# A change to a kernel

A Trainium2 kernel in Tile for eight cores. Each change is traced through the code before it is run; then its result is given, and at the end why.

## The inputs

From the reference program:

~~~python
D_MODEL = 2048
BATCH = 1
SEQ = 256
DEPTH = 1
HEAD_DIM = 128
N_HEADS_A = D_MODEL // (2 * HEAD_DIM)
N_KV_A = 2
N_HEADS_B = D_MODEL // (2 * HEAD_DIM)
N_KV_B = 2
N_HEADS = N_HEADS_A + N_HEADS_B
MIX_WIDTH = N_HEADS * HEAD_DIM
IDX_HEADS = 16
IDX_DIM = 64
TOPK_MAX = 256
WINDOW = 128
Q_BLOCK = 128
D_FF = 11 * D_MODEL // 4
CONV_WIDTH = 3
N_MOD = 6
EPS = 1e-6
NEG = -1e30
IN_WIDTH = (N_HEADS_A * HEAD_DIM + 2 * N_KV_A * HEAD_DIM + IDX_HEADS * IDX_DIM + IDX_DIM + IDX_HEADS
            + N_HEADS_B * HEAD_DIM + 2 * N_KV_B * HEAD_DIM)
kernel_name = "hymba_dsa_swa_sink_alibi_convffn_adaln"
_drawn_inputs = setup_float32
def setup_float32(seed: int = 0) -> dict:
    key = jax.random.key(0)
    ks = jax.random.split(key, 16)
    f32 = jnp.float32
    D = D_MODEL
    nrm = lambda k, shape, s: jax.random.normal(k, shape, f32) * s
    return {
        "x": nrm(ks[0], (BATCH, SEQ, D), 1.0),
        "c": nrm(ks[1], (BATCH, D), 1.0),
        "w_ada": nrm(ks[2], (DEPTH, D, N_MOD * D), 0.5 * D ** -0.5),
        "b_ada": nrm(ks[3], (DEPTH, N_MOD * D), 0.02),
        "g_mix": 1.0 + nrm(ks[4], (DEPTH, D), 0.02),
        "w_in": nrm(ks[5], (DEPTH, D, IN_WIDTH), D ** -0.5),
        "sinks": nrm(ks[6], (DEPTH, N_HEADS_B), 1.0),
        "w_o": nrm(ks[7], (DEPTH, MIX_WIDTH, D), MIX_WIDTH ** -0.5),
        "g_ffn": 1.0 + nrm(ks[8], (DEPTH, D), 0.02),
        "w_gate": nrm(ks[9], (DEPTH, D, D_FF), D ** -0.5),
        "w_up": nrm(ks[10], (DEPTH, D, D_FF), D ** -0.5),
        "conv_w": nrm(ks[11], (DEPTH, CONV_WIDTH, D_FF), CONV_WIDTH ** -0.5),
        "conv_b": nrm(ks[12], (DEPTH, D_FF), 0.02),
        "w_down": nrm(ks[13], (DEPTH, D_FF, D), D_FF ** -0.5),
        "g_final": 1.0 + nrm(ks[14], (D,), 0.02),
    }
def setup_float32(seed=0):
    import zlib
    import numpy as np
    out = dict(_drawn_inputs(seed))
    spreads = {}
    factors = {'g_mix': 3.582, 'sinks': 8.372, 'g_ffn': 8.0, 'conv_b': 23.875, 'g_final': 7.625}
    for name, (base, spread) in spreads.items():
        noise = np.random.default_rng([zlib.crc32(name.encode()), seed]).standard_normal(out[name].shape)
        drawn = base * np.exp(spread * noise) if base else spread * noise
        out[name] = __import__('jax').numpy.asarray(drawn.astype(out[name].dtype))
    for name, factor in factors.items():
        out[name] = (out[name] * factor).astype(out[name].dtype)
    return out
def setup_inputs():
    return {k: jnp.asarray(v).astype(jnp.bfloat16) for k, v in setup_float32(0).items()}
~~~

## The kernel

This version passes the check below.

~~~python
import ml_dtypes
import numpy as np
from concourse import mybir
import concourse.bass as bass
BF = mybir.dt.bfloat16
F32 = mybir.dt.float32
ALU = mybir.AluOpType
ACT = mybir.ActivationFunctionType
AX = mybir.AxisListType
ET = mybir.EngineType
CO = ("core_a", "core_b", "hbm")
GROUPS = [list(range(8))]
D = 2048
NEG = -1e30
EPS = 1e-6
PICKED = -3e38
QS = 128.0 ** -0.5
def input_shard_spec():
    return {
        "x": (None, CO, None),
        "w_gate": (None, None, CO),
        "w_up": (None, None, CO),
        "w_o": (None, None, CO),
    }
def _tables():
    bf = ml_dtypes.bfloat16
    slopes = (2.0 ** (-8.0 * np.arange(1, 17, dtype=np.float32) / 16)).astype(np.float32)
    sl = [slopes[0::2], slopes[1::2]]
    p = np.arange(128)
    ca = np.zeros((128, 160), np.float32)
    ca[:, :128] = np.eye(128)
    ca[p, 128 + p % 32] = 1.0
    cb = np.zeros((46, 512), np.float32)
    def parts(s):
        for row in range(3):
            part = s.astype(bf).astype(np.float32)
            yield row, part
            s = s - part
    for br in range(2):
        for g in range(2):
            o = (br * 2 + g) * 128
            cb[p % 32, o + p] = 1.0
            s = sl[br][g * 4 + p // 32]
            for row, part in parts(s):
                cb[40 + row, o + p] = part
            for row, part in parts(s * (p % 32)):
                cb[43 + row, o + p] = part
            cb[32 + g * 4 + p // 32, o + p] = 1.0
    per = np.zeros((8, 38, 2, 258), np.float32)
    j = np.arange(256)
    for r in range(8):
        t = 32 * r + np.arange(32)
        dist = t[:, None] - j[None, :]
        per[r, :32, 0, :256] = np.where(dist >= 0, 0.0, NEG)
        per[r, :32, 1, :256] = np.where((dist >= 0) & (dist < 128), 0.0, NEG)
        per[r, 32:35, :, :256] = j
        per[r, 32:35, 1, 256] = 32 * r
        per[r, 35:38, 1, 256] = 1.0
    par = np.zeros((8, 64, 2), np.float32)
    for r in range(8):
        par[r, :, r % 2] = 1.0
    return ca.astype(bf), cb.astype(bf), per.reshape(8, 38, 516).astype(bf), par
def kernel(tc, ins, outs):
    with tc.manual_schedule(engines={ET.PE, ET.Activation, ET.DVE, ET.SP}):
        _body(tc, ins, outs)
def _body(tc, ins, outs):
    nc = tc.nc
    out = outs[0][0]
    ca_np, cb_np, per_np, par_np = _tables()
    ca_d = nc.inline_tensor(ca_np, name="tabca")
    cb_d = nc.inline_tensor(cb_np, name="tabcb")
    per_d = nc.inline_tensor(per_np, name="tabcore")
    par_d = nc.inline_tensor(par_np, name="tabpar")
    apid = nc.scalar.partition_id()
    vpid = nc.vector.partition_id()
    gpid = nc.gpsimd.partition_id()
    AG = ("repeat", "R p f -> S p R f")
    A2A = ("rearrange", "R p S f -> S p R f")
    def opened(n, shared):
        return tc.collective(replica_groups=GROUPS, shared_outs=shared, sems=n)
    def send(cc, sem, o, i, kind):
        inc = cc.remote_dma_broadcast_einops(o, i, remote_sem=sem, **{kind[0]: kind[1]})
        return inc, cc.last_trigger
    def after(inst, deps):
        for d in deps:
            tc.add_manual_dep(inst.ins, d.ins.name, mybir.DependencyInfo(mybir.DependencyClass.Sync, mybir.DependencyReason.DATA), reason="load order")
    def ld(o, i, deps=()):
        inst = nc.sync.dma_start(out=o, in_=i)
        after(inst, deps)
        return inst
    with (
        tc.sbuf_pool(name="w", bufs=1) as wp,
        tc.sbuf_pool(name="sb", bufs=1) as sb,
        tc.psum_pool(name="ps", bufs=8) as pp,
    ):
        def ps(dt=F32):
            n = 512 if dt == F32 else 1024
            return pp.tile([128, n], dt, name="ps", tag="ps")
        def pre_table(func):
            nc.scalar.activation(out=junk[:], in_=one[:], func=func)
        def warm(n, src=None):
            p = ps()
            for _ in range(n):
                nc.tensor.matmul(p[:, 0:512], lhsT=ca[:, 0:128], rhs=wkv[:, 0:4, :] if src is None else src, start=True, stop=True)
        one = sb.tile([128, 1], F32, name="one")
        nc.vector.memset(one[:], 1.0)
        epst = sb.tile([128, 1], F32, name="epst")
        nc.vector.memset(epst[:], EPS)
        junk = sb.tile([128, 1], F32, name="junk")
        moda = sb.tile([128, 8, 3], F32, name="moda")
        shia = sb.tile([128, 8, 2], F32, name="shia")
        xTt = sb.tile([128, 16, 292], BF, name="xTt", tag="h", bufs=3)
        xTa = xTt[:].rearrange("p k c -> p (k c)")[:, 0:4096].rearrange("p (r k t) -> p r k t", r=8, k=16)
        xTav = xTa.rearrange("p r k t -> p r (k t)")
        qia = sb.tile([128, 8, 2, 32], BF, name="qia")
        qiav = qia[:].rearrange("p s h t -> p s (h t)")
        kxa = sb.tile([128, 8, 2, 32], BF, name="kxa")
        kxav = kxa[:].rearrange("p r e t -> p r (e t)")
        kva = sb.tile([128, 8, 256], BF, name="kva")
        qa = sb.tile([128, 8, 2, 32], BF, name="qa")
        qav = qa[:].rearrange("p s h t -> p s (h t)")
        oall = [sb.tile([128, 8, 256], BF, name=f"oa{br}") for br in range(2)]
        ya = [sb.tile([128, 8, 258], BF, name=f"ya{j}", tag="y4", bufs=2) for j in range(2)]
        sa = sb.tile([128, 8, 2], F32, name="sa")
        kr = sb.tile([80, 8, 33], F32, name="kr")
        col1 = opened(13, [moda[:], shia[:], xTav, kr[:], qiav, kxav, kva[:], qav, oall[0][:], oall[1][:], ya[0][:], ya[1][:], sa[:]])
        cc1 = col1.__enter__()
        free = list(cc1.sems)
        def post(o, i, kind):
            sem = free.pop(0)
            inc, trig = send(cc1, sem, o, i, kind)
            return sem, inc, o
        def arrive(*posts):
            for sem, inc, o in posts:
                cc1.wait_inc(sem, inc, acquire=[o])
        ca = sb.tile([128, 160], BF, name="ca")
        ld(ca[:], ca_d[:, :])
        cin = sb.tile([128, 16], BF, name="cin")
        ld(cin[:], ins["c"][0].rearrange("(p k) -> p k", k=16))
        x32t = wp.tile([128, 16, 256], BF, name="x32", tag="wa", bufs=4)
        x32 = x32t[0:32].rearrange("p k c -> p (k c)")[:, 0:2048]
        ld(x32, ins["x"][0])
        pid = nc.sync.partition_id()
        pre_table(ACT.Exp)
        rows = sb.tile([14, 128], BF, name="rows")
        nc.scalar.dma_start(
            out=rows[0:12, :],
            in_=ins["b_ada"][0].rearrange("(m r j p) -> m r j p", m=6, r=8, j=2)[:, bass.ds(apid, 1), :, :],
        )
        nc.scalar.dma_start(out=rows[12:14, :], in_=ins["g_mix"][0][bass.ds(apid * 256, 256)].rearrange("(j p) -> j p", j=2))
        wada = ins["w_ada"][0].rearrange("(p k) (m n) -> p k m n", k=16, m=6)
        wa = {}
        def load_ada(m, deps=(), hs=(0, 1)):
            if 0 in hs:
                wa[m] = wp.tile([128, 16, 256], BF, name=f"wa{m}", tag="wa", bufs=4)
            for h in hs:
                ld(wa[m][:, h * 8:h * 8 + 8, :], wada[:, h * 8:h * 8 + 8, m, bass.ds(pid * 256, 256)], deps if h == hs[0] else ())
        load_ada(1)
        win = ins["w_in"][0].rearrange("(k p) n -> p k n", p=128)
        wkr = wp.tile([128, 2, 80], BF, name="wkr")
        ld(wkr[:], win[:, bass.ds(pid * 2, 2), 2560:2640])
        load_ada(0)
        wqi = wp.tile([128, 16, 128], BF, name="wqi", tag="wqi")
        def load_qi(k0, k1, deps=()):
            ld(wqi[:, k0:k1, :], win[:, k0:k1, bass.ds(pid * 128 + 1536, 128)], deps)
        load_qi(0, 8)
        per = sb.tile([46, 2, 258], BF, name="per")
        nc.vector.memset(per[32:46], 0.0)
        onesf = sb.tile([128, 128], F32, name="onesf")
        nc.vector.memset(onesf[:], 1.0)
        onesb = sb.tile([128, 128], BF, name="onesb")
        nc.vector.memset(onesb[:], 1.0)
        ones = onesb[:, 0:1]
        ident = ca[:, 0:128]
        px0 = ps(BF)
        for k in range(16):
            nc.tensor.transpose(px0[:, k * 32:k * 32 + 32], x32[:, k * 128:k * 128 + 128], ident[0:32, 0:32])
        xs = sb.tile([128, 16, 32], BF, name="xs")
        nc.vector.tensor_copy(xs[:].rearrange("p k t -> p (k t)"), px0[:, 0:512])
        ce = sb.tile([128, 16], F32, name="ce")
        nc.scalar.activation(out=ce[:], in_=cin[:], func=ACT.Exp, scale=-1.0)
        nc.vector.tensor_scalar(out=ce[:], in0=ce[:], scalar1=1.0, scalar2=None, op0=ALU.add)
        nc.vector.reciprocal(out=ce[:], in_=ce[:])
        nc.vector.tensor_tensor(out=ce[:], in0=cin[:], in1=ce[:], op=ALU.mult)
        sc = sb.tile([128, 16, 2], BF, name="sc")
        nc.vector.tensor_copy(sc[:, :, 0], ce[:])
        nc.vector.tensor_tensor(out=sc[:, :, 1], in0=ce[:], in1=sc[:, :, 0], op=ALU.subtract)
        pre_table(ACT.Sqrt)
        vec = sb.tile([128, 18], F32, name="vec")
        identf = sb.tile([128, 128], F32, name="identf")
        self32 = sb.tile([128, 32], F32, name="self32")
        def ada_mm(m, hs=(0, 1), p=None):
            p = ps() if p is None else p
            for h in hs:
                for j in range(2):
                    for k in range(h * 8, h * 8 + 8):
                        nc.tensor.matmul(p[:, 2 * j:2 * j + 2], lhsT=wa[m][:, k, j * 128:j * 128 + 128], rhs=sc[:, k, :],
                                         start=(h + j + k == 0), stop=(k == 15), skip_group_check=True)
            return p
        def ada_out(p, m, dst, gain=None):
            q = sb.tile([128, 2, 2], F32, name="adq", bufs=2)
            nc.vector.tensor_copy(q[:].rearrange("p j c -> p (j c)"), p[:, 0:4])
            nc.vector.tensor_tensor(out=q[:, :, 0], in0=q[:, :, 0], in1=q[:, :, 1], op=ALU.add)
            last = nc.vector.tensor_tensor(out=(dst if gain is None else q[:, :, 1]), in0=q[:, :, 0], in1=vec[:, 2 * m:2 * m + 2], op=ALU.add)
            if gain is not None:
                last = nc.vector.scalar_tensor_tensor(out=dst, in0=q[:, :, 1], scalar=1.0, in1=vec[:, gain:gain + 2], op0=ALU.add, op1=ALU.mult)
            return last
        def ada(m, dst, gain=None):
            return ada_out(ada_mm(m), m, dst, gain)
        mod2 = sb.tile([128, 2], F32, name="mod2")
        WW = sb.tile([128, 16, 292], BF, name="WW", tag="h", bufs=3)
        mod = sb.tile([128, 3], F32, name="mod")
        nc.vector.memset(mod[:, 2:3], 0.0)
        nc.scalar.activation(out=WW[0:32].rearrange("p k c -> p (k c)")[:, 0:2048], in_=x32, func=ACT.Square, accum_out=mod[0:32, 2:3])
        p1 = ada_mm(1)
        pv = ps(BF)
        nc.tensor.transpose(pv[:, 0:14], rows[:], ident[0:14, 0:14])
        nc.vector.tensor_copy(vec[:, 0:14], pv[:, 0:14])
        lastm = ada_out(p1, 1, mod[:, 0:2], gain=12)
        pmod = post(moda[:], mod[:], AG)
        px = post(xTav, xs[:].rearrange("p k t -> p (k t)"), AG)
        nc.vector.tensor_copy(identf[:], ident)
        nc.vector.tensor_copy(self32[:], ca[:, 128:160])
        load_qi(8, 12, [lastm])
        load_qi(12, 16)
        wkv = wp.tile([128, 16, 128], BF, name="wkv")
        def load_kv(h, deps=()):
            ld(wkv[:, h * 8:h * 8 + 8, :], win[:, h * 8:h * 8 + 8, bass.ds(pid * 128 + (pid // 4) * 2128 + 1024, 128)], deps)
        load_kv(0)
        perv = per_d[:, :, :].rearrange("r p (b j) -> r p b j", b=2)[bass.ds(pid, 1)].rearrange("r p b j -> (r p) b j")
        ld(per[0:32], perv[0:32])
        ld(per[40:46], perv[32:38])
        ld(per[32:40, 1, 256:257], ins["sinks"][0].rearrange("(h o) -> h o", o=1))
        gfr = sb.tile([128, 256], BF, name="gfr")
        ld(gfr[:], ins["g_final"][bass.ds(pid * 256, 256)].partition_broadcast(128))
        par = sb.tile([64, 2], F32, name="par")
        ld(par[:], par_d[:, :, :][bass.ds(pid, 1)].rearrange("r p c -> (r p) c"))
        cb = sb.tile([46, 512], BF, name="cb")
        ld(cb[:], cb_d[:, :])
        wks = sb.tile([128, 2, 2, 80], BF, name="wks")
        for j in range(2):
            nc.scalar.activation(out=wks[:, 0, j, :], in_=wkr[:, j, :], func=ACT.Copy, scale=mod[:, j:j + 1])
            nc.vector.scalar_tensor_tensor(out=wks[:, 1, j, :], in0=wkr[:, j, :], scalar=mod[:, j:j + 1], in1=wks[:, 0, j, :], op0=ALU.mult, op1=ALU.subtract)
        p0 = ada_mm(0)
        lastm0 = ada_out(p0, 0, mod2[:])
        psh = post(shia[:], mod2[:], AG)
        sho = sb.tile([128, 2, 2], BF, name="sho")
        nc.vector.tensor_copy(sho[:, :, 0], mod2[:])
        nc.vector.tensor_tensor(out=sho[:, :, 1], in0=mod2[:], in1=sho[:, :, 0], op=ALU.subtract)
        warm(8, wa[1][:, 0:2, :])
        arrive(pmod)
        acol = moda[:, :, 0:2]
        def asc(k):
            return moda[:, k // 2, k % 2:k % 2 + 1]
        Wh, Wl = WW[:, :, 0:128], WW[:, :, 128:256]
        def whi(k):
            nc.scalar.activation(out=Wh[:, k, :], in_=wqi[:, k, :], func=ACT.Copy, scale=asc(k))
        def wlo(k):
            nc.vector.scalar_tensor_tensor(out=Wl[:, k, :], in0=wqi[:, k, :], scalar=asc(k), in1=Wh[:, k, :], op0=ALU.mult, op1=ALU.subtract)
        hT = sb.tile([128, 16, 292], BF, name="hT", tag="h", bufs=3)
        ALL = slice(0, 257)
        def hk(k, eng):
            o = hT[:, k, 0:256].rearrange("p (r t) -> p r t", r=8)
            if eng is nc.scalar:
                nc.scalar.activation(out=o, in_=xTa[:, :, k, :], func=ACT.Copy, scale=asc(k))
            else:
                eng.tensor_scalar(out=o, in0=xTa[:, :, k, :], scalar1=asc(k), scalar2=None, op0=ALU.mult)
        pqi = ps()
        def mqi(k):
            for e, part in enumerate((Wh, Wl)):
                nc.tensor.matmul(pqi[:, 0:256], lhsT=part[:, k, :], rhs=xTa[:, :, k, :], start=(k == 0 and e == 0), stop=(k == 15 and e == 1))
        rs8 = sb.tile([32, 8], F32, name="rs8")
        nc.scalar.activation(out=rs8[:], in_=moda[0:32, :, 2:3].rearrange("p r o -> p (r o)"), func=ACT.Sqrt, scale=1.0 / D, bias=epst[0:32, :])
        nc.vector.reciprocal(out=rs8[:], in_=rs8[:])
        dss = sb.tile([32, 8, 32], F32, name="dss", tag="dss")
        nc.vector.tensor_tensor(out=dss[:], in0=self32[0:32].unsqueeze(1).broadcast_to([32, 8, 32]), in1=rs8[:].unsqueeze(2).broadcast_to([32, 8, 32]), op=ALU.mult)
        rstd_b = sb.tile([128, 256], F32, name="rstd_b")
        for k in range(8):
            whi(k)
            wlo(k)
        arrive(px)
        for k in (7, 8):
            hk(k, nc.gpsimd)
        for k in (0, 1, 2):
            hk(k, nc.scalar)
        xTo = sb.tile([128, 2, 8, 1, 32], BF, name="xTo")
        for j in range(2):
            nc.vector.tensor_copy(xTo[:, j], xTa[:, :, bass.ds(vpid * 2 + j, 1), :])
        for k in (3, 4, 5, 6):
            hk(k, nc.vector)
        for k in range(4):
            mqi(k)
        pki = ps()
        for j in range(2):
            for e in range(2):
                nc.tensor.matmul(pki[0:80, 0:256], lhsT=wks[:, e, j, :], rhs=xTo[:, j].rearrange("p r o t -> p (r o t)"), start=(j + e == 0), stop=(j + e == 2), skip_group_check=True)
        for j in range(2):
            nc.tensor.matmul(pki[0:80, 256:258], lhsT=wkr[:, j, :], rhs=sho[:, j, :], start=False, stop=(j == 1), skip_group_check=True)
        pss = ps()
        nc.tensor.matmul(pss[:, 0:256], lhsT=onesf[0:32, :], rhs=dss[:].rearrange("p r t -> p (r t)"), start=True, stop=True)
        for k in range(4, 8):
            mqi(k)
        for k in range(8, 10):
            whi(k)
            wlo(k)
        pks = sb.tile([80, 8, 33], F32, name="pks")
        nc.scalar.copy(out=pks[:, :, 1:33], in_=pki[0:80, 0:256].rearrange("p (s t) -> p s t", s=8))
        nc.scalar.copy(out=rstd_b[:], in_=pss[:, 0:256])
        lastpk = nc.vector.tensor_reduce(out=pks[:, :, 0], in_=pki[0:80, 256:258].unsqueeze(1).broadcast_to([80, 8, 2]), axis=AX.X, op=ALU.add)
        pkr = post(kr[:], pks[:], A2A)
        load_kv(1, [lastpk])
        wq = wp.tile([128, 16, 256], BF, name="wq", tag="wq")
        def load_q(h, deps=()):
            ld(wq[:, h * 8:h * 8 + 8, :], win[:, h * 8:h * 8 + 8, bass.ds(pid * 256 + (pid // 4) * 1616, 256)], deps)
        load_q(0)
        load_q(1)
        for k in (9, 10, 11, 12, 13):
            hk(k, nc.gpsimd)
        arrive(psh)
        shc = sb.tile([128, 16, 2], BF, name="shc")
        shf = shia[:].rearrange("p r j -> p (r j)")
        nc.vector.tensor_copy(shc[:, :, 0], shf)
        nc.vector.tensor_tensor(out=shc[:, :, 1], in0=shf, in1=shc[:, :, 0], op=ALU.subtract)
        nc.vector.tensor_copy(hT[:, :, 256], shf)
        pb = ps()
        def mpb(ks):
            for k in ks:
                nc.tensor.matmul(pb[:, 0:2], lhsT=wqi[:, k, :], rhs=shc[:, k, :], start=(k == 0), stop=(k == 15))
        mqi(8)
        mqi(9)
        mpb(range(12))
        for k in range(10, 16):
            whi(k)
            wlo(k)
            mqi(k)
            if k == 12:
                mpb(range(12, 16))
        for k in (14, 15):
            hk(k, nc.scalar)
        qi = sb.tile([128, 256], F32, name="prj", bufs=3)
        c = sb.tile([128, 1], F32, name="bw", bufs=4)
        arrive(pkr)
        kc = sb.tile([80, 33], F32, name="kc")
        nc.vector.tensor_reduce(out=c[:], in_=pb[:, 0:2], axis=AX.X, op=ALU.add)
        nc.vector.tensor_reduce(out=kc[:], in_=kr[:].rearrange("p r c -> p c r"), axis=AX.X, op=ALU.add)
        nc.vector.tensor_tensor(out=kc[:, 1:33], in0=kc[:, 1:33], in1=rstd_b[0:80, bass.ds(vpid * 32, 32)], op=ALU.mult)
        nc.vector.tensor_tensor(out=qi[:], in0=pqi[:, 0:256], in1=rstd_b[:], op=ALU.mult)
        qis = sb.tile([128, 8, 2, 32], BF, name="qis")
        q3 = qi[:].rearrange("p (s t) -> p s t", s=8)
        half = [slice(0, 64), slice(64, 128)]
        kx = sb.tile([128, 2, 32], BF, name="kx")
        for h in range(2):
            nc.scalar.activation(out=kx[half[h], 0, :], in_=kc[0:64, 1:33], func=ACT.Identity, bias=kc[0:64, 0:1])
        nc.scalar.activation(out=qis[half[0], :, 0, :], in_=q3[half[0]], func=ACT.Identity, bias=c[half[0], :])
        pre_table(ACT.Exp)
        nc.vector.tensor_scalar(out=qis[half[1], :, 1, :], in0=q3[half[1]], scalar1=c[half[1], :], scalar2=None, op0=ALU.add)
        for h in range(2):
            nc.vector.scalar_tensor_tensor(out=kx[half[h], 1, :], in0=kc[0:64, 1:33], scalar=kc[0:64, 0:1], in1=kx[half[h], 0, :], op0=ALU.add, op1=ALU.subtract)
        pkx = post(kxav, kx[:].rearrange("p e t -> p (e t)"), AG)
        for h in (1, 0):
            hp, lp = half[h], half[1 - h]
            lastq = nc.vector.scalar_tensor_tensor(out=qis[lp, :, h, :], in0=q3[hp], scalar=c[hp, :], in1=qis[hp, :, h, :], op0=ALU.add, op1=ALU.subtract)
        pqia = post(qiav, qis[:].rearrange("p s h t -> p s (h t)"), A2A)
        rowsb = sb.tile([4, 128], BF, name="rowsb")
        ld(rowsb[0:2, :], ins["g_ffn"][0].rearrange("(r j p) -> r j p", r=8, j=2)[bass.ds(pid, 1)].rearrange("r j p -> (r j) p"))
        ld(rowsb[2:4, :], ins["g_final"].rearrange("(r j p) -> r j p", r=8, j=2)[bass.ds(pid, 1)].rearrange("r j p -> (r j) p"))
        cvr = sb.tile([4, 704], BF, name="cvr")
        ld(cvr[0:3, :], ins["conv_w"][0][:, bass.ds(pid * 704, 704)])
        ld(cvr[3:4, :], ins["conv_b"][:, bass.ds(pid * 704, 704)])
        wgu = wp.tile([128, 16, 1408], BF, name="wgu")
        wgv = ins["w_gate"][0].rearrange("(k p) n -> p k n", p=128)
        wuv = ins["w_up"][0].rearrange("(k p) n -> p k n", p=128)
        def load_gu(lo, hi, src, slo, deps=(), hs=(0, 1), n=8):
            for h in hs:
                ld(wgu[:, h * n:h * n + n, lo:hi], src[:, h * n:h * n + n, slo:slo + hi - lo], deps if h == hs[0] else ())
        wown = sb.tile([80, 2, 32], BF, name="wown")
        wsrc = kc[64:80, 1:33]
        nc.vector.tensor_scalar(out=wown[64:80, 0, :], in0=wsrc, scalar1=kc[64:80, 0:1], scalar2=None, op0=ALU.add)
        nc.vector.scalar_tensor_tensor(out=wown[64:80, 1, :], in0=wsrc, scalar=kc[64:80, 0:1], in1=wown[64:80, 0, :], op0=ALU.add, op1=ALU.subtract)
        pkv = ps()
        def kvmm(ks):
            for k in ks:
                nc.tensor.matmul(pkv[:, 0:257], lhsT=wkv[:, k, :], rhs=hT[:, k, ALL], start=(k == 0), stop=(k == 15))
        pqh = [ps(), ps()]
        def qmm(h, ks):
            for k in ks:
                nc.tensor.matmul(pqh[h][:, 0:257], lhsT=wq[:, k, h * 128:h * 128 + 128], rhs=hT[:, k, ALL], start=(k == 0), stop=(k == 15))
        kvmm(range(16))
        pw = ps()
        for e in range(2):
            nc.tensor.matmul(pw[0:32, 0:16], lhsT=wown[64:80, e, :], rhs=ca[64:80, 64:80], start=(e == 0), stop=(e == 1))
        def finq(p, scale=QS):
            raw = sb.tile([128, 258], F32, name="gs", bufs=2)
            nc.scalar.activation(out=raw[:, 0:257], in_=p[:, 0:257], func=ACT.Copy, scale=scale)
            nc.gpsimd.tensor_tensor(out=raw[:, 0:256], in0=raw[:, 0:256], in1=rstd_b[:], op=ALU.mult)
            return raw[:, 256:257], raw[:, 0:256]
        kvs = sb.tile([128, 256], BF, name="kvs")
        fc, fv = finq(pkv, 1.0)
        qmm(0, range(6))
        arrive(pkx, pqia)
        wsel = sb.tile([128, 4], F32, name="wsel")
        for h in range(4):
            nc.vector.tensor_copy(wsel[h * 32:h * 32 + 32, :], pw[0:32, 0:16].rearrange("p (c h) -> p c h", h=4)[:, :, h])
        selw = sb.tile([128, 2, 32], F32, name="selw")
        for c4 in range(2):
            nc.vector.tensor_scalar(out=selw[:, c4, :], in0=self32[:], scalar1=wsel[:, 2 + c4:3 + c4], scalar2=None, op0=ALU.mult)
        psc = ps()
        nc.tensor.matmul(psc[0:32, 0:256], lhsT=ca[0:32, 0:32], rhs=per[0:32, 0, 0:256], start=True, stop=False)
        sps = []
        for c4 in range(4):
            p = ps()
            qv = qia[:, 2 * c4:2 * c4 + 2, :, :]
            for e in range(2):
                nc.tensor.matmul(p[:, 0:256], lhsT=qv, rhs=kxa[:, :, e, :], start=(e == 0), stop=(e == 1))
            sps.append(p)
        rw = [sb.tile([128, 256], F32, name="rw", bufs=4) for _ in range(4)]
        nc.vector.tensor_scalar(out=rw[0][:], in0=sps[0][:, 0:256], scalar1=0.0, scalar2=wsel[:, 0:1], op0=ALU.max, op1=ALU.mult)
        for c4 in (1, 2, 3):
            nc.scalar.activation(out=rw[c4][:], in_=sps[c4][:, 0:256], func=ACT.Relu)
        lastkv = nc.scalar.activation(out=kvs[:], in_=fv, func=ACT.Identity, bias=fc)
        pkva = post(kva[:], kvs[:], AG)
        load_ada(2, [lastq])
        wo = wp.tile([128, 16, 256], BF, name="wo", tag="wo")
        wov = ins["w_o"][0].rearrange("(k p) n -> p k n", p=128)
        ld(wo[:, 8:16, :], wov[:, 8:16, :])
        load_ada(4, [lastkv], (0,))
        load_ada(4, (), (1,))
        nc.vector.scalar_tensor_tensor(out=rw[0][:], in0=rw[1][:], scalar=wsel[:, 1:2], in1=rw[0][:], op0=ALU.mult, op1=ALU.add)
        qmm(0, range(6, 11))
        nc.tensor.matmul(psc[0:32, 0:256], lhsT=selw[:, 0, :], rhs=rw[2][:], start=False, stop=False)
        nc.tensor.matmul(psc[0:32, 0:256], lhsT=self32[:], rhs=rw[0][:], start=False, stop=False)
        nc.tensor.matmul(psc[0:32, 0:256], lhsT=selw[:, 1, :], rhs=rw[3][:], start=False, stop=True)
        qmm(0, range(11, 16))
        qmm(1, range(16))
        work = sb.tile([32, 256], F32, name="work")
        m8 = sb.tile([32, 8, 8], F32, name="m8")
        def topk(rounds):
            for r in rounds:
                cur = psc[0:32, 0:256] if r == 0 else work[:]
                nc.vector.max(out=m8[:, r, :], in_=cur)
                nc.vector.match_replace(out=work[:], in_to_replace=m8[:, r, :], in_values=cur, imm_value=PICKED)
        qs = sb.tile([128, 8, 2, 32], BF, name="qs")
        def qfin(h, c, qf):
            return nc.scalar.activation(out=qs[:, :, h, :], in_=qf.rearrange("p (s t) -> p s t", s=8), func=ACT.Identity, bias=c)
        f0 = finq(pqh[0])
        qfin(0, *f0)
        f1 = finq(pqh[1])
        lastqq = qfin(1, *f1)
        arrive(pkva, post(qav, qs[:].rearrange("p s h t -> p s (h t)"), A2A))
        ld(wo[:, 0:8, :], wov[:, 0:8, :], [lastqq])
        load_ada(3)
        def load_g0(k0, k1, deps=()):
            ld(wgu[:, k0:k1, 0:256], wgv[:, k0:k1, 0:256], deps)
        load_g0(0, 2)
        mv = sb.tile([128, 8], F32, name="mv")
        topk(range(0, 4))
        xT = sb.tile([128, 2, 256], F32, name="xT", tag="xT")
        for j in range(2):
            nc.scalar.copy(out=xT[:, j].rearrange("p (r o t) -> p r o t", r=8, o=1), in_=xTa[:, :, bass.ds(apid * 2 + j, 1), :])
        osend, lg, P, PT, nms, dens, pts = {}, {}, {}, {}, {}, {}, {}
        for br in range(2):
            osend[br] = sb.tile([128, 8, 32], BF, name=f"os{br}")
        ON = [(br, g) for br in (1, 0) for g in range(2)]
        mb = sb.tile([32, 256], BF, name="mb")
        def logits(br, g):
            R0 = br * 4 + g * 2
            nc.tensor.matmul(lg[br, g][:, 0:256], lhsT=qa[:, R0:R0 + 2, :, :], rhs=kva[:, br * 4 + g, :], start=False, stop=(br == 1), skip_group_check=True)
        def lconst(br, g):
            lg[br, g] = ps()[:, 0:256 + br]
            o = (br * 2 + g) * 128
            nc.tensor.matmul(lg[br, g], lhsT=cb[0:46, o:o + 128], rhs=per[0:46, br, 0:256 + br], start=True, stop=False, skip_group_check=True)
        def picked(g):
            nc.tensor.matmul(lg[0, g][:, 0:256], lhsT=cb[0:32, g * 128:g * 128 + 128], rhs=mb[:], start=False, stop=True, skip_group_check=True)
        def rowmax(br, g):
            nm = nms[br, g] = sb.tile([128, 1], F32, name="nm", bufs=4)
            nc.vector.tensor_reduce(out=nm[:], in_=lg[br, g], axis=AX.X, op=ALU.max, negate=True)
        def exps(br, g):
            P[br, g] = sb.tile([128, 258], BF, name="P", bufs=4)
            den = dens[br, g] = sb.tile([128, 1], F32, name="den", bufs=4)
            nc.scalar.activation(out=P[br, g][:, 0:256 + br], in_=lg[br, g], func=ACT.Exp, bias=nms[br, g][:], accum_out=den[:])
        def scalep(br, g):
            nc.vector.reciprocal(out=dens[br, g][:], in_=dens[br, g][:])
            nc.vector.tensor_scalar(out=P[br, g][:, 0:256], in0=P[br, g][:, 0:256], scalar1=dens[br, g][:], scalar2=None, op0=ALU.mult)
        def turn(br, g):
            pts[br, g] = ps(BF)
            for i in range(2):
                nc.tensor.transpose(pts[br, g][:, i * 128:i * 128 + 128], P[br, g][:, i * 128:i * 128 + 128], ident)
        def ptcopy(br, g, act):
            PT[br, g] = sb.tile([128, 2, 128], BF, name="PT", bufs=4)
            o, i = PT[br, g][:].rearrange("p i c -> p (i c)"), pts[br, g][:, 0:256]
            if act:
                nc.scalar.copy(out=o, in_=i)
            else:
                nc.vector.tensor_copy(o, i)
        def values(br, g, act):
            po = ps()
            for i in range(2):
                nc.tensor.matmul(po[:, 0:128], lhsT=vn[:, br, g, i, :], rhs=PT[br, g][:, i, :], start=(i == 0), stop=(i == 1))
            o, i = osend[br][:, g * 4:g * 4 + 4, :].rearrange("p h t -> p (h t)"), po[:, 0:128]
            return nc.scalar.copy(out=o, in_=i) if act else nc.vector.tensor_copy(o, i)
        vn = sb.tile([128, 2, 2, 2, 128], BF, name="vn")
        for br in (1, 0):
            p = ps(BF)
            for g in range(2):
                for i in range(2):
                    o = (g * 2 + i) * 128
                    nc.tensor.transpose(p[:, o:o + 128], kva[:, br * 4 + 2 + g, i * 128:i * 128 + 128], ident)
            nc.scalar.copy(out=vn[:, br].rearrange("p g i d -> p (g i d)"), in_=p[:, 0:512])
        pvb = ps(BF)
        nc.tensor.transpose(pvb[:, 0:4], rowsb[:], ident[0:4, 0:4])
        nc.scalar.copy(out=vec[:, 14:18], in_=pvb[:, 0:4])
        for br, g in ON:
            lconst(br, g)
        warm(4)
        for br, g in ON:
            logits(br, g)
        p2a = ada_mm(2)
        cvt = sb.tile([128, 6, 5], F32, name="cvt")
        pc = ps(BF)
        for f in range(6):
            w = 128 if f < 5 else 64
            nc.tensor.transpose(pc[0:w, f * 4:f * 4 + 4], cvr[:, f * 128:f * 128 + w], ident[0:4, 0:4])
        topk(range(4, 7))
        rowmax(1, 0)
        cur7 = work[:]
        nc.vector.max(out=m8[:, 7, :], in_=cur7)
        rowmax(1, 1)
        nc.vector.match_replace(out=work[:], in_to_replace=m8[:, 7, :], in_values=cur7, imm_value=PICKED)
        exps(1, 0)
        exps(1, 1)
        nc.scalar.copy(out=cvt[:, 0:5, 0:4], in_=pc[:, 0:20].rearrange("p (f c) -> p f c", c=4))
        nc.scalar.copy(out=cvt[0:64, 5, 0:4], in_=pc[0:64, 20:24])
        warm(2)
        nc.vector.tensor_scalar(out=mb[:], in0=work[:], scalar1=-2e38, scalar2=NEG, op0=ALU.is_gt, op1=ALU.mult)
        scalep(1, 0)
        scalep(1, 1)
        for g in range(2):
            picked(g)
        turn(1, 0)
        turn(1, 1)
        warm(2)
        rowmax(0, 0)
        rowmax(0, 1)
        ptcopy(1, 0, True)
        ptcopy(1, 1, True)
        exps(0, 0)
        exps(0, 1)
        values(1, 0, False)
        lastb = values(1, 1, False)
        poB = post(oall[1][:], osend[1][:].rearrange("p h t -> p (h t)"), AG)
        load_g0(2, 5, [lastb])
        p4a = ada_mm(4)
        warm(1)
        for g in range(2):
            scalep(0, g)
            turn(0, g)
        for g in range(2):
            ptcopy(0, g, g == 0)
        for g in range(2):
            lasto = values(0, g, g == 0)
        poA = post(oall[0][:], osend[0][:].rearrange("p h t -> p (h t)"), AG)
        p3a = ada_mm(3)
        arrive(poB, poA)
        pre_table(ACT.Sqrt)
        load_g0(5, 9, [lasto])
        load_g0(9, 12)
        load_g0(12, 16)
        ada_out(p2a, 2, mv[:, 0:2])
        ada_out(p4a, 4, mv[:, 2:4], gain=14)
        ada_out(p3a, 3, mv[:, 4:6])
        ga = sb.tile([128, 2], F32, name="ga")
        nc.vector.tensor_tensor(out=ga[:], in0=mv[:, 0:2], in1=mv[:, 2:4], op=ALU.mult)
        xa = [sb.tile([128, 256], F32, name="prj", bufs=3) for _ in range(2)]
        for j in range(2):
            nc.vector.tensor_scalar(out=xa[j][:], in0=xT[:, j, :], scalar1=mv[:, 2 + j:3 + j], scalar2=None, op0=ALU.mult)
        nc.vector.tensor_reduce(out=cvt[:, 0:5, 4], in_=cvt[:, 0:5, 0:3], axis=AX.X, op=ALU.add)
        nc.vector.tensor_reduce(out=cvt[0:64, 5, 4:5], in_=cvt[0:64, 5, 0:3], axis=AX.X, op=ALU.add)
        x1 = sb.tile([128, 2, 256], F32, name="x1")
        ys = sb.tile([128, 2, 258], BF, name="ys")
        sq = sb.tile([128, 2, 256], BF, name="sq", tag="sq")
        pm = [ps(), ps()]
        def mixmm(j, br, hs=range(8)):
            for h in hs:
                nc.tensor.matmul(
                    pm[j][:, 0:256], lhsT=wo[:, br * 8 + h, j * 128:j * 128 + 128],
                    rhs=oall[br][:].rearrange("p r (h t) -> p r h t", h=8)[:, :, h, :],
                    start=(br == 1 and h == 0), stop=(br == 0 and h == 7))
        mixmm(0, 1)
        mixmm(1, 1)
        for j in range(2):
            nc.vector.tensor_copy(ys[:, j, 256:258], mv[:, 4 + j:5 + j].broadcast_to([128, 2]))
        s1 = sb.tile([128, 2], F32, name="s1")
        py = []
        for j in range(2):
            mixmm(j, 0)
            lasty = nc.vector.scalar_tensor_tensor(out=ys[:, j, 0:256], in0=pm[j][:, 0:256], scalar=ga[:, j:j + 1], in1=xa[j][:], op0=ALU.mult, op1=ALU.add)
            nc.vector.scalar_tensor_tensor(out=x1[:, j, :], in0=pm[j][:, 0:256], scalar=mv[:, j:j + 1], in1=xT[:, j, :], op0=ALU.mult, op1=ALU.add)
            nc.scalar.activation(out=sq[:, j, :], in_=x1[:, j, :], func=ACT.Square)
            py.append(post(ya[j][:], ys[:, j, :], AG))
        warm(3)
        arrive(*py)
        def gu(p, col, j, Rs=range(8)):
            for R in Rs:
                nc.tensor.matmul(p[:, 0:258], lhsT=wgu[:, 2 * R + j, col:col + 128], rhs=ya[j][:, R, :], start=(j == 0 and R == 0), stop=(j == 1 and R == 7))
        pgu = {}
        for f in range(2):
            pgu[f] = (ps(), ps())
        gu(pgu[0][0], 0, 0, range(7))
        p = ps()
        for i in range(2):
            for j in range(2):
                nc.tensor.matmul(p[:, i:i + 1], lhsT=sq[:, j, i * 128:i * 128 + 128], rhs=ones, start=(j == 0), stop=(j == 1))
        lasts = nc.vector.tensor_copy(s1[:], p[:, 0:2])
        py.append(post(sa[:], s1[:], AG))
        arrive(py[-1])
        col1.__exit__(None, None, None)
        load_gu(704, 960, wuv, 0, [lasty], range(2), 4)
        load_gu(704, 960, wuv, 0, [lasts], range(2, 4), 4)
        load_gu(256, 704, wgv, 256, (), range(4), 4)
        load_gu(960, 1408, wuv, 256, (), range(4), 4)
        wd = []
        wdn = ins["w_down"][0]
        wdv = wdn.rearrange("(r q) n -> q r n", r=8)
        def load_wd(f, deps=()):
            if f % 2 == 0:
                wd.append(wp.tile([128, 2, 8, 256], BF, name=f"wd{f // 2}", tag="wa", bufs=4))
            if f < 4:
                ld(wd[f // 2][:, f % 2].rearrange("p r c -> p (r c)"), wdn[bass.ds(pid * 704 + f * 128, 128), :], deps)
            elif f == 4:
                ld(wd[2][:, 0], wdv[512:640, :, bass.ds(pid * 256, 256)], deps)
            else:
                for e in range(2):
                    ld(wd[2][e * 64:e * 64 + 64, 1, 0:4, :], wdn.rearrange("(r e q) n -> e q r n", e=2, q=704)[e][640:704, :, bass.ds(pid * 256, 256)], deps)
        PARTS = [(64 * n, 64) for n in range(4)]
        hb = [sb.tile([128, 16, 292], BF, name=f"hb{i}", tag="h", bufs=3)[:].rearrange("p k c -> p (k c)") for i in range(3)]
        aall = {4 + i: hb[0][:, i * 2048:i * 2048 + 2048].rearrange("p (r t) -> p r t", r=8) for i in range(2)}
        qsend, qrecv = ([hb[i][:, n * 1024:n * 1024 + 1024].rearrange("p (r t) -> p r t", r=8) for n in range(4)] for i in (1, 2))
        fa = [wp.tile([128, 8, 256], BF, name="fa0", tag="wq"), wp.tile([128, 8, 256], BF, name="fa1", tag="wo")]
        fs = [sb.tile([128, 256], BF, name=f"fs{q}") for q in range(2)]
        fsum = [sb.tile([128, 1], F32, name=f"fsum{q}") for q in range(2)]
        HALF = [slice(0, 64), slice(64, 128)]
        ssa = [sb.tile([128, 8, 1], F32, name=f"ssa{q}") for q in range(2)]
        col2 = opened(12, [ssa[0][:], ssa[1][:], aall[4], aall[5]] + qrecv + [fa[q][h] for q in range(2) for h in HALF])
        cc2 = col2.__enter__()
        free2 = list(cc2.sems)
        def post2(o, i, kind):
            sem = free2.pop(0)
            inc, trig = send(cc2, sem, o, i, kind)
            return sem, inc, o
        def arrive2(*posts):
            for sem, inc, o in posts:
                cc2.wait_inc(sem, inc, acquire=[o])
        rb = sb.tile([128, 256], F32, name="rb")
        pa, lasta, ats = [], [], []
        sgs, bts = {}, {}
        def gate_part(f, pg, mid=None, last=None):
            w = 128 if f < 5 else 64
            gs = sb.tile([128, 258], F32, name="gs", bufs=2)
            bt = bts[f] = sb.tile([128, 2], F32, name="bt", bufs=3)
            nc.vector.tensor_tensor(out=gs[0:w, 2:258], in0=pg[0:w, 0:256], in1=rb[0:w, :], op=ALU.mult)
            nc.vector.tensor_scalar(out=gs[0:w, 0:2], in0=pg[0:w, 256:258], scalar1=-1.0, scalar2=None, op0=ALU.mult)
            nc.vector.tensor_scalar(out=bt[0:w, 0:1], in0=pg[0:w, 256:257], scalar1=cvt[0:w, f, 4:5], scalar2=cvt[0:w, f, 3:4], op0=ALU.mult, op1=ALU.add)
            cv = sgs[f] = sb.tile([128, 256], F32, name="cv", bufs=3)
            nc.scalar.activation(out=cv[0:w, :], in_=gs[0:w, 2:258], func=ACT.Identity, scale=cvt[0:w, f, 2:3], bias=bt[0:w, 0:1])
            if mid is not None:
                nc.vector.tensor_copy(wg5[:, :, mid * 64:mid * 64 + 64], wgu[:, :, mid * 704 + 640:mid * 704 + 704])
            nc.vector.scalar_tensor_tensor(out=cv[0:w, :], in0=gs[0:w, 1:257], scalar=cvt[0:w, f, 1:2], in1=cv[0:w, :], op0=ALU.mult, op1=ALU.add)
            nc.vector.scalar_tensor_tensor(out=cv[0:w, :], in0=gs[0:w, 0:256], scalar=cvt[0:w, f, 0:1], in1=cv[0:w, :], op0=ALU.mult, op1=ALU.add)
            if last is not None:
                last()
            nc.scalar.activation(out=cv[0:w, :], in_=cv[0:w, :], func=ACT.Silu)
        def up_part(f, pu):
            w = 128 if f < 5 else 64
            bt, sg = bts[f], sgs[f]
            us = sb.tile([128, 256], F32, name="us", bufs=2)
            nc.vector.tensor_tensor(out=us[0:w, :], in0=pu[:, 0:256], in1=rb[128 - w:128, :], op=ALU.mult)
            nc.vector.tensor_copy(bt[0:w, 1:2], pu[:, 256:257])
            at = sb.tile([128, 256], BF, name=f"a{f}") if f < 5 else a5
            if f == 5:
                for e in range(2):
                    sgm = sb.tile([128, 256], F32, name="prj", bufs=3)
                    nc.scalar.activation(out=sgm[0:64, :], in_=sg[0:64, :], func=ACT.Copy, scale=par[:, e:e + 1])
                    la = nc.vector.scalar_tensor_tensor(out=at[e * 64:e * 64 + 64, :], in0=us[0:64, :], scalar=bt[0:64, 1:2], in1=sgm[0:64, :], op0=ALU.add, op1=ALU.mult)
                lasta.append(la)
                return
            lasta.append(nc.vector.scalar_tensor_tensor(out=at[:], in0=us[0:w, :], scalar=bt[0:w, 1:2], in1=sg[0:w, :], op0=ALU.add, op1=ALU.mult))
            ats.append(at)
            if f > 3:
                pa.append(post2(aall[f], at[:], AG))
        for b in range(2):
            if b == 0:
                for j in range(2):
                    for Rs in (range(7), (7,)):
                        for f in range(2):
                            if f + j > 0 or len(Rs) == 1:
                                gu(pgu[f][0], f * 128, j, Rs)
            else:
                for R in range(0, 8, 2):
                    for f in range(2):
                        for j in range(2):
                            gu(pgu[f][1], 704 + f * 128, j, (R, R + 1))
                    if R == 0:
                        tot = sb.tile([128, 2], F32, name="tot")
                        nc.vector.tensor_reduce(out=tot[:], in_=sa[:].rearrange("p r i -> p i r"), axis=AX.X, op=ALU.add)
                        nc.scalar.activation(out=tot[:], in_=tot[:], func=ACT.Sqrt, scale=1.0 / D, bias=epst[:])
                        nc.vector.reciprocal(out=tot[:], in_=tot[:])
                        th = sb.tile([128, 2, 2], BF, name="th")
                        nc.vector.tensor_copy(th[:, 0, :], tot[:])
                        nc.vector.tensor_tensor(out=th[:, 1, :], in0=tot[:], in1=th[:, 0, :], op=ALU.subtract)
                        dg = sb.tile([128, 2, 2, 128], BF, name="dg", tag="dss")
                        for e in range(2):
                            nc.vector.tensor_tensor(out=dg[:, e], in0=ident.unsqueeze(1).broadcast_to([128, 2, 128]), in1=th[:, e, :].unsqueeze(2).broadcast_to([128, 2, 128]), op=ALU.mult)
                        pr = ps()
                        for e in range(2):
                            nc.tensor.matmul(pr[:, 0:256], lhsT=onesb[:], rhs=dg[:, e].rearrange("p i t -> p (i t)"), start=(e == 0), stop=(e == 1))
                        nc.scalar.copy(out=rb[:], in_=pr[:, 0:256])
                        pre_table(ACT.Silu)
                        for f in range(2):
                            gate_part(f, pgu[f][0])
        for f in range(2):
            up_part(f, pgu[f][1][:, :])
        for f in range(4):
            load_wd(f)
        a5 = sb.tile([128, 256], BF, name="a5")
        def tiles_mm(cols):
            p = [ps() for _ in cols]
            for R in range(0, 8, 2):
                for q, col in zip(p, cols):
                    for j in range(2):
                        gu(q, col, j, (R, R + 1))
            return p
        F3 = (2, 3, 4)
        wg5 = wp.tile([128, 16, 128], BF, name="wg5", tag="wqi")
        pg3 = dict(zip(F3, tiles_mm([f * 128 for f in F3])))
        pu3 = {f: tiles_mm([704 + f * 128])[0] for f in F3}
        gate_part(2, pg3[2], 0)
        gate_part(3, pg3[3], 1)
        up_part(2, pu3[2][:, :])
        gate_part(4, pg3[4])
        up_part(3, pu3[3][:, :])
        up_part(4, pu3[4][:, :])
        load_ada(5)
        load_wd(4, [lasta[4]])
        p5 = ps()
        for j in range(2):
            for R in range(8):
                nc.tensor.matmul(p5[:, 0:258], lhsT=wg5[:, 2 * R + j, :], rhs=ya[j][:, R, :], start=(j + R == 0), stop=(j == 1 and R == 7))
        pq = []
        def spread(n):
            for s in range(0, 8, 4):
                p = ps()
                for f in range(4):
                    for i in range(8):
                        nc.tensor.matmul(p[:, i * 64:i * 64 + 64], lhsT=wd[f // 2][:, f % 2, s + i // 2, i % 2 * 128:i % 2 * 128 + 128], rhs=ats[f][:, n * 64:n * 64 + 64],
                                         start=(f + i == 0), stop=(f == 3), skip_group_check=True)
                sent = nc.scalar.copy(out=qsend[n][:, s:s + 4, :], in_=p[:, 0:512].rearrange("p (s t) -> p s t", s=4))
            pq.append(post2(qrecv[n], qsend[n], A2A))
            return sent
        gate_part(5, p5, last=lambda: spread(0))
        up_part(5, p5[64:128, :])
        x2 = sb.tile([128, 2, 256], BF, name="x2")
        sqj = sb.tile([128, 256], F32, name="prj", bufs=3)
        fo = wp.tile([128, 2, 8, 256], BF, name="fo", tag="wa", bufs=4)
        def down(p, n, fr):
            t0, w = PARTS[n]
            for f in fr:
                for R in range(8 if f < 5 else 4):
                    for j in range(2):
                        nc.tensor.matmul(p[:, j * w:j * w + w], lhsT=wd[2][:, f % 2, R, j * 128:j * 128 + 128], rhs=aall[f][:, R if f < 5 else 2 * R, t0:t0 + w],
                                         start=(f == 4 and R + j == 0), stop=(f == 5 and R == 3), skip_group_check=True)
        def resid(n):
            tk = slice(64 * n, 64 * n + 64)
            for j in range(2):
                nc.vector.scalar_tensor_tensor(out=x2[:, j, tk], in0=pd[n][:, j * 64:j * 64 + 64], scalar=mv[:, 6 + j:7 + j], in1=x1[:, j, tk], op0=ALU.mult, op1=ALU.add)
        def turned(n):
            tk = slice(64 * n, 64 * n + 64)
            pf = [ps(BF), ps(BF)]
            for p in pf:
                for j in range(2):
                    nc.tensor.transpose(p[0:64, j * 128:j * 128 + 128], x2[:, j, tk], ident)
            return pf
        def owner(n, pf):
            q, hp = n // 2, HALF[n % 2]
            nc.scalar.activation(out=sqj[hp, :], in_=pf[0][0:64, 0:256], func=ACT.Square, accum_out=fsum[q][hp, :])
            nc.vector.tensor_tensor(out=fs[q][hp, :], in0=pf[1][0:64, 0:256], in1=gfr[0:64, :], op=ALU.mult)
            first = [post2(ssa[q][:], fsum[q][:], AG)] if n % 2 else []
            return first + [post2(fa[q][hp], fs[q][hp, :], AG)]
        r3 = [sb.tile([128, 1], F32, name=f"r3{q}") for q in range(2)]
        def rsum(q):
            nc.vector.tensor_reduce(out=r3[q][:], in_=ssa[q][:].rearrange("p r o -> p (r o)"), axis=AX.X, op=ALU.add)
        def rroot(q):
            nc.scalar.activation(out=r3[q][:], in_=r3[q][:], func=ACT.Sqrt, scale=1.0 / D, bias=epst[:])
        def rinv(q):
            nc.vector.reciprocal(out=r3[q][:], in_=r3[q][:])
        def store(q, rows, r0, r1, act=False):
            o = fo[rows, q, r0:r1, :]
            i = fa[q][rows, r0:r1, :]
            if act:
                nc.scalar.activation(out=o, in_=i, func=ACT.Copy, scale=r3[q][rows, :])
            else:
                nc.vector.tensor_scalar(out=o, in0=i, scalar1=r3[q][rows, :], scalar2=None, op0=ALU.mult)
            t0 = q * 128 + rows.start
            (nc.scalar if act else nc.sync).dma_start(out=out[t0:t0 + rows.stop - rows.start, r0 * 256:r1 * 256].rearrange("p (r c) -> p r c", c=256), in_=o)
        def gather(n):
            arrive2(pq[n])
            qsum = sb.tile([128, 2, 64], F32, name="qsum", bufs=4)
            nc.vector.tensor_reduce(out=qsum[:].rearrange("p j t -> p (j t)"), in_=qrecv[n].rearrange("p r t -> p t r"), axis=AX.X, op=ALU.add)
            return qsum
        def update(n, qsum):
            tk = slice(n * 64, n * 64 + 64)
            for j in range(2):
                nc.scalar.activation(out=qsum[:, j, :], in_=qsum[:, j, :], func=ACT.Copy, scale=mv[:, 6 + j:7 + j])
            nc.gpsimd.tensor_tensor(out=x1[:, :, tk], in0=qsum[:], in1=x1[:, :, tk], op=ALU.add)
        spread(1)
        pa.append(post2(aall[5], a5[:], AG))
        pre_table(ACT.Sqrt)
        load_wd(5, [spread(2)])
        spread(3)
        q3 = [gather(0), gather(1)]
        arrive2(*pa)
        a5e = aall[5].rearrange("p (r e) t -> p r e t", e=2)
        nc.vector.tensor_tensor(out=a5e[:, :, 0, :], in0=a5e[:, :, 0, :], in1=a5e[:, :, 1, :], op=ALU.add)
        ada(5, mv[:, 6:8])
        q3.append(gather(2))
        for n in range(3):
            update(n, q3[n])
        pd = [ps() for _ in range(4)]
        for f in (4, 5):
            for n in range(2):
                down(pd[n], n, [f])
        down(pd[2], 2, [4, 5])
        resid(0)
        resid(1)
        t0 = turned(0)
        g0 = owner(0, t0)
        t1 = turned(1)
        down(pd[3], 3, [4])
        arrive2(pq[3])
        for r in range(8):
            nc.tensor.matmul(pd[3][:, 0:128], lhsT=ident, rhs=qrecv[3][:, r, :], start=False, stop=False, skip_group_check=True)
        down(pd[3], 3, [5])
        resid(2)
        g1 = owner(1, t1)
        t2 = turned(2)
        resid(3)
        g2 = owner(2, t2)
        t3 = turned(3)
        arrive2(g1[0])
        rsum(0)
        rroot(0)
        rinv(0)
        g3 = owner(3, t3)
        ALLP = slice(0, 128)
        arrive2(g0[0], g1[1])
        store(0, ALLP, 0, 4)
        store(0, ALLP, 4, 8)
        arrive2(g3[0])
        rsum(1)
        rroot(1)
        rinv(1)
        arrive2(g2[0], g3[1])
        store(1, ALLP, 0, 4)
        store(1, ALLP, 6, 8, True)
        store(1, ALLP, 4, 6)
        col2.__exit__(None, None, None)
~~~

## The check

Each version is built for the chip and then run in the instruction-level simulator with its race detector on. The run must end, and the outputs must be finite and agree with the reference within bounds. A version can fail by a data race, a semaphore race, a deadlock, NaN or inf, wrong values, a read of memory that it has not written, or a refusal by the build. The simulator fills memory that was never written with NaN and refuses most reads of bytes that still belong to an earlier tile. Tile gives a tile its slot at its first write; tiles of one tag take their slots in the order in which the code first writes them, while other ready work may be reordered; a deadlock over slots is found when the kernel is built.

## Change 1, to the kernel above

~~~diff
--- before.py
+++ after.py
@@ -826,18 +826,17 @@
             update(n, q3[n])
         pd = [ps() for _ in range(4)]
         for f in (4, 5):
-            for n in range(2):
+            for n in range(3):
                 down(pd[n], n, [f])
-        down(pd[2], 2, [4, 5])
         resid(0)
         resid(1)
         t0 = turned(0)
         g0 = owner(0, t0)
-        t1 = turned(1)
-        down(pd[3], 3, [4])
         arrive2(pq[3])
         for r in range(8):
             nc.tensor.matmul(pd[3][:, 0:128], lhsT=ident, rhs=qrecv[3][:, r, :], start=False, stop=False, skip_group_check=True)
+        t1 = turned(1)
+        down(pd[3], 3, [4])
         down(pd[3], 3, [5])
         resid(2)
         g1 = owner(1, t1)
~~~

### Trace

1. Hunk by hunk, no judgement.
 - `for n in range(2)` becomes `range(3)` and `down(pd[2], 2, [4, 5])` goes: `pd[2]` is now filled inside the f loop, 4 before 5. It touches three PSUM banks of tag "ps".
 - `arrive2(pq[3])` and the eight `lhsT=ident` matmuls over `qrecv[3]` move above `t1 = turned(1)` and `down(pd[3], 3, [4])`. It touches `pd[3][:, 0:128]`, one col2 semaphore and the first-write order of tag "ps".

2. First hunk. `down` uses `start=(f == 4 and R + j == 0)`. Trip f=4: n=0, 1, 2 each issue 16 matmuls, the first with start, in separate banks. Trip f=5: four R, two j, eight matmuls without start, the last pair with `stop`. For `pd[2]`, start clears its bank, j=0 writes columns 0:64, and j=1 finds clear bits on 64:128 and overwrites. Later R and f=5 add. No other start reaches that bank, so the sums equal the earlier ones. Operands `wd[2][:, 0]`, `wd[2][:, 1, 0:4]`, `aall[4]` and `aall[5]` are covered by `arrive2(*pa)`, the `a5e` add and the loads written earlier. The hunk is sound.

3. Could the new slot order deadlock? First writes now run pd0, pd1, pd2, t0 (2 tiles), pd3, t1 (2 tiles): eight tiles over `bufs=8`. The t2 pair needs two more slots, and pd0 and pd1 have been read by `resid(0)` and `resid(1)`, both written earlier. The t3 pair needs two more, and pd2 is read by `resid(2)` and t0[0] by `owner(0, t0)`, both written earlier. Every release precedes its need in program order.

4. Could the earlier `arrive2(pq[3])` wait for something behind it? `pq[3]` is posted in `spread(3)`, before `q3 = [gather(0), gather(1)]`, and needs nothing from `turned(1)` or `owner(1, ...)`. Each core posts it before reaching its own wait. The semaphore is taken once by `free2.pop(0)` and waited once, here, so neither a hang nor a mixed count arises.

5. Are the identity operands readable at the new place? `qrecv[3]` is acquired in the line just above; `ident` is `ca[:, 0:128]`, loaded at the start. Output is [128, 128] fp32, 512 bytes of a 2 KiB bank. Legal.

6. What does `pd[3]` hold when these matmuls run? All eight are `start=False`, and they are now the bank's first writers under this tile. Counting first writes backwards with slots taken in turn: pd3, t0 (2), pd2, pd1, pd0, ada(5), and spread(3)'s second tile make eight, so the previous owner would be spread(3)'s first tile, with columns 0:512 written and bits set. Trip r=0 would then add to old finite partials; r=7 leaves old partials plus the eight-core sum. The exact slot rests on the allocator, but step 7 does not depend on it.

7. Does that content survive? Next writer: `down(pd[3], 3, [4])`, first matmul f=4, R=0, j=0 with `start=True`. The Trainium skill's PSUM page states that such a matmul clears the written bits over the whole 2 KiB bank in the quadrants it writes. Its M is 128, so all four quadrants. Columns 0:64 are overwritten by R=0, j=0; columns 64:128 have clear bits and are overwritten by R=0, j=1. R=1 onward adds, then f=5 adds. PE writes land in issue order, so this holds on every schedule. The contribution of `qrecv[3]` is lost, together with any stale data.

8. Does anything else supply it? `update(n, ...)` runs only for `range(3)`, so block 3 has no other path. `resid(3)` therefore reads chunks f=4 and f=5 only, without f=0..3: 4 × 128 of each core's 704 columns are missing for tokens 192..255. With `g_ffn` scaled by 8, the product of up and gate activations is large, so the missing term is no rounding matter. It also enters `fsum[1]` and thus `r3[1]` for those tokens.

9. Would a check stop it? The moved matmuls and `down` both pass `skip_group_check=True`. Whether the simulator counts accumulation onto an inherited bank as a refused read is not settled by the printed lines; the matmul is itself the tile's first write.

10. Weighing: the lost sum in step 7 is certain and finite; a refusal of the accumulation in step 6 is only possible. The forecast is finite wrong output in the last 64 tokens.

Verdict before the run: it gives wrong values (chance of passing: 3 in 100).

### Result

The version read memory that it had not written, or went out of bounds.

~~~text
concourse.bass_interp.WorkerFailure: Worker process crashed during simulation: 1 (exit code 1), 3 (exit code 1), 4 (exit code 1), 5 (exit code 1), 7 (exit code 1), 8 (exit code 1)
Worker 1 raised RuntimeError: Attempt to read data for psum tensor ps_1612 (id: 70) accessed memory that's potentially conflicting with
- ps_1482 (line 98, id: 64)
(The other workers' errors are in this exception's `raised`, and on stderr.)
~~~

## Trying a fix

Steps 6 and 9 found this fault. The tile named first, `ps_1612`, is likely `pd[3]`: the eight `start=False` identity matmuls are now its first writers, so they accumulate onto bytes still belonging to `ps_1482`, an earlier tile of tag "ps". A repair must put `down(pd[3], 3, [4])`, which carries the start, ahead of them; that also restores the sum lost in step 7.

~~~diff
--- before.py
+++ after.py
@@ -833,9 +833,9 @@
         t0 = turned(0)
         g0 = owner(0, t0)
+        down(pd[3], 3, [4])
         arrive2(pq[3])
         for r in range(8):
             nc.tensor.matmul(pd[3][:, 0:128], lhsT=ident, rhs=qrecv[3][:, r, :], start=False, stop=False, skip_group_check=True)
         t1 = turned(1)
-        down(pd[3], 3, [4])
         down(pd[3], 3, [5])
         resid(2)
~~~

The first matmul into `pd[3]` now has `start=True`: columns 0:64 are overwritten, then 64:128 onto clear bits, and both identity and f=5 matmuls add. The identity matmuls stay ahead of `turned(1)` as the change wanted. The slot order is pd0 to pd2, the t0 pair, pd3, the t1 pair: eight tiles, and later tiles reuse slots whose readers are written earlier. A deadlock over slots is the remaining, small risk. Chance of passing: 93 in 100.

The patched version passed the check.

The pass confirms that the version builds without a deadlock over slots and that its values agree with the reference; the patched version was not run on a chip. The patch cures the fault: the tile is opened by a start and the eight-core sum is kept. It gives up one part of the change, the identity matmuls ahead of `down(pd[3], 3, [4])`; they still precede `turned(1)`. The try's "Steps 6 and 9 found this fault" credits step 9 too much: it left the refusal open. Its "A repair must put" is too strong as well: a start on the first identity matmul, with the start taken off `down(pd[3], 3, [4])`, would also open the tile before anything accumulates and would keep the sum.

## Why change 1 failed

The check refuses most reads of bytes that still belong to an earlier tile, and an accumulating matmul reads wherever the written bit is set. Before the change, the start in `down(pd[3], 3, [4])` came first and protected the eight matmuls. The Trainium skill's PSUM page agrees on the bits. A chip would be harmed: `down` would then overwrite the stale sum and the `qrecv[3]` sum with it, giving finite wrong values and no error.

The trace in hindsight. Step 6 reached the cause: "Trip r=0 would then add to old finite partials". Step 9 then left it open as "not settled by the printed lines", and step 10 ranked it below the lost sum. The check's text states the refusal, and it comes during the run, before any output is compared. Step 10 so put a later fault first.

Step 9's remark that the matmul "is itself the tile's first write" protects nothing, since a first write that accumulates also reads. `skip_group_check=True` does not supply a start either.

The lost sum of steps 7 and 8 is real in the code, though the failing run stopped before any values were compared: 4 × 128 = 512 of each core's 704 columns. The patched version lacks it, because the only start on `pd[3]` now comes before the eight matmuls.

To carry over. When a change moves a `start=False` matmul ahead of the matmul that opened its PSUM tile, check which is now the first write into the recycled bank, and whether a later `start` wipes the sum. Where the written bits are set, count the accumulating first write as a read; of bytes that still belong to an earlier tile, the check refuses it before any output is compared.
